# A change to a kernel

A Trainium2 kernel in Tile. Each change is traced through the code before it is run; then its result is given, and at the end why.

## The inputs

From the reference program:

~~~python
D_MODEL = 1024
BATCH = 1
SEQ = 1024
DEPTH = 1
MIX_WIDTH = D_MODEL
D_CONV = MIX_WIDTH // 2
D_SSM = MIX_WIDTH - D_CONV
CONV_HEAD_DIM = 64
CONV_HEADS = D_CONV // CONV_HEAD_DIM
CONV_WIDTH = 3
SSM_GROUP_CH = 16
SSM_GROUPS = D_SSM // SSM_GROUP_CH
SSM_STATE = 64
D_FF = 256 * ((8 * D_MODEL // 3 + 255) // 256)
N_MOD = 9
EPS = 1e-6
DT_MIN = 1e-3
DT_MAX = 1e-1
kernel_name = "hymba_conv_s5_macaron_adaln_layer"
~~~

The reference program's inputs, by name, type and shape:

~~~text
x: float32 [1, 1024, 1024]
cond: float32 [1, 1024]
w_mod: float32 [1, 1024, 9216]
b_mod: float32 [1, 9216]
ffn1_norm: float32 [1, 1024]
ffn1_w_gate: float32 [1, 1024, 2816]
ffn1_w_up: float32 [1, 1024, 2816]
ffn1_w_down: float32 [1, 2816, 1024]
mix_norm: float32 [1, 1024]
w_in: float32 [1, 1024, 2048]
conv_w: float32 [1, 3, 512]
lambda_re: float32 [1, 32, 64]
lambda_im: float32 [1, 32, 64]
log_dt: float32 [1, 32]
ssm_b_re: float32 [1, 32, 64, 16]
ssm_b_im: float32 [1, 32, 64, 16]
ssm_c_re: float32 [1, 32, 16, 64]
ssm_c_im: float32 [1, 32, 16, 64]
ssm_d: float32 [1, 512]
glu_w: float32 [1, 512, 512]
glu_b: float32 [1, 512]
out_norm_conv: float32 [1, 512]
out_norm_ssm: float32 [1, 512]
w_out: float32 [1, 1024, 1024]
ffn2_norm: float32 [1, 1024]
ffn2_w_gate: float32 [1, 1024, 2816]
ffn2_w_up: float32 [1, 1024, 2816]
ffn2_w_down: float32 [1, 2816, 1024]
final_norm: float32 [1024]
~~~

## The kernel

This version passes the check below. Parts that the changes do not touch are left out, as marked.

~~~python
import bisect
import math
from collections import deque
from contextlib import ExitStack
import numpy as np
import concourse.bass as bass
import concourse.tile as tile
from concourse import mybir
from concourse._compat import with_exitstack
from concourse.masks import make_identity
F32 = mybir.dt.float32
F32R = mybir.dt.float32r
I32 = mybir.dt.int32
# ... lines 14 to 16 left out
DRAM = bass.MemoryType.DRAM
P = 128
D = 1024
S = 1024
HALF = 512
KT = D // P
DFF = 2816
NF = DFF // P
NGRP = NF // 2
EPS = 1e-6
G = 32
CH = 16
TAU = 8
# ... lines 30 to 37 stand in the diff
RC2 = float(np.float32(np.round((TWO_PI - RC1) * 2.0**20) / 2.0**20))
RC3 = float(np.float32(TWO_PI - RC1 - RC2))
ROUND = 12582912.0
EXP_C = [1.9875691500e-4, 1.3981999507e-3, 8.3334519073e-3, 4.1665795894e-2, 1.6666665459e-1, 5.0000001201e-1]
class Clock:
    def __init__(self, period):
        self.now, self.period, self.n = 0, period, 0
        self.due, self.side = [], deque()
    def after(self, ticks, fn):
        self.n += 1
        bisect.insort(self.due, (self.now + ticks, self.n, fn))
# ... lines 49 to 54 left out
    def step(self):
        if self.side:
            try:
                next(self.side[0])
            except StopIteration:
                self.side.popleft()
    def until(self, done):
        while not done():
            self.due.pop(0)[2]()
    def drain(self):
# ... lines 65 to 83 stand in the diff
            src = self.raws[i // 2][:, i % 2, :]
# ... lines 85 to 92 stand in the diff
                self.load(self.split // 2 + self.ahead)
    def take(self, n=1):
        self.pump()
        got = self.tiles[self.given : self.given + n]
        assert len(got) == n
        self.given += n
        return got
    def free(self, n=1):
# ... lines 101 to 109 stand in the diff
    scratch = pool("scratch", space=DRAM)
    mm_ps = pool("mm_ps", bufs=6, space=PSUM)
    sm_ps = pool("sm_ps", bufs=2, space=PSUM)
    xp = pool("xp")
    hp = pool("hp", bufs=32)
    rawp = pool("rawp", bufs=3)
    hlp = pool("hlp", bufs=4)
    tmp = pool("tmp", bufs=4)
    def ps(name):
        return mm_ps.tile([P, HALF], F32, tag="mm", name=name)
    def sm(shape, name):
        return sm_ps.tile(shape, F32, tag="sm", name=name)
# ... lines 122 to 141 stand in the diff
    def load_x(h):
        for k in range(KT // 2):
            SP.dma_start(xt[k][h][:], x_d[h, :, 2 * k : 2 * k + 2, :])
    def mm3(out, w, k, act, first, last, tok=slice(0, HALF)):
        hi, lo = w
        ah, al = (a[:, tok] for a in act)
        if isinstance(k, tuple):
            wsel = k
        else:
            wsel = (slice(None), k, slice(None))
        T.matmul(out, lhsT=hi[wsel], rhs=ah, start=first, stop=False)
        T.matmul(out, lhsT=hi[wsel], rhs=al, start=False, stop=False)
        T.matmul(out, lhsT=lo[wsel], rhs=ah, start=False, stop=last)
        clock.tick()
    def split_act(src, name):
        hi = hp.tile([P, HALF], F32R, tag="h", name=name + "h")
        lo = hp.tile([P, HALF], F32R, tag="h", name=name + "l")
        A.copy(hi[:], src)
        V.tensor_tensor(out=lo[:], in0=src, in1=hi[:].bitcast(F32), op=ALU.subtract)
        return hi, lo
    class Sumsq:
# ... lines 163 to 207 stand in the diff
        lo = hp.tile([P, HALF], F32R, tag="h", name=f"{name}l{k}_{h}")
        sh = mods[:, n, k : k + 1]
        V.scalar_tensor_tensor(out=t[:], in0=x[k][h], scalar=scl[:, n, k : k + 1], in1=bc[:], op0=ALU.mult, op1=ALU.mult)
        A.activation(hi[:], t[:], AF.Identity, bias=sh)
        V.scalar_tensor_tensor(out=lo[:], in0=t[:], scalar=sh, in1=hi[:].bitcast(F32), op0=ALU.add, op1=ALU.subtract)
        return hi, lo
    def norm_into(act, h, ss, n, name):
        def use(bc):
            got = []
# ... lines 217 to 223 stand in the diff
        V.tensor_tensor(out=dst, in0=src, in1=cols[:, C_BMOD + n * KT + lo : C_BMOD + n * KT + hi], op=ALU.add)
        if kind == 1:
            gn = (C_N1, C_N2, C_N3)[i]
# ... lines 227 to 257 stand in the diff
        V.tensor_tensor(out=af[:], in0=sg[:], in1=pu[:], op=ALU.mult)
        ah = ap_.tile([P, HALF], F32R, tag=f"ah{fi}_{h}", name=name + "ah")
        al = ap_.tile([P, HALF], F32R, tag=f"al{fi}_{h}", name=name + "al")
        A.copy(ah[:], af[:])
        V.tensor_tensor(out=al[:], in0=af[:], in1=ah[:].bitcast(F32), op=ALU.subtract)
        a_tiles[fi, h] = (ah, al)
# ... lines 264 to 268 left out
    def down(h, wd, a_tiles, n, name, after, tok=slice(0, HALF)):
        for d0 in range(0, KT, 4):
            outs = [ps(f"{name}d{d}_{h}_{tok.start}") for d in range(d0, d0 + 4)]
# ... lines 272 to 280 left out
    def halves(g, act, n, name, a_tiles, fis, after=None):
# ... lines 282 to 294 left out
    def by_half(g, act, n, name, after, pieces):
# ... lines 296 to 306 left out
        for h in range(2):
            pg1 = proj(wg, act[h], f"{name}g1_{h}")
            pu1 = proj(wu, act[h], f"{name}u1_{h}")
            if h:
                ws.free(2)
            gu_evac(1, h, pg1, pu1, a_tiles, f"{name}_1_{h}")
            for tok in pieces[h]:
                down(h, wd, a_tiles, n, name, after, tok)
# ... lines 315 to 389 stand in the diff
    bps = []
    def cmul(pool_, dst, a, b, shape, nm):
        n = int(np.prod(shape[1:]))
        width = 576 if bps else 256
        f = "p (a b) -> p a b" if len(shape) == 3 else None
        def tt(q):
            t = pool_.tile([P, width], F32, tag="bt", name=f"{nm}{q}", bufs=4)[:, :n]
# ... lines 397 to 399 left out
        V.tensor_tensor(out=t[0], in0=ar, in1=br, op=ALU.mult)
        V.tensor_tensor(out=t[1], in0=ai, in1=bi, op=ALU.mult)
        V.tensor_tensor(out=t[2], in0=ar, in1=bi, op=ALU.mult)
        V.tensor_tensor(out=t[3], in0=ai, in1=br, op=ALU.mult)
        V.tensor_tensor(out=dr, in0=t[0], in1=t[1], op=ALU.subtract)
        V.tensor_tensor(out=di, in0=t[2], in1=t[3], op=ALU.add)
    def ssm_base(sb1):
        lam = sb.tile([P, 4, G], F32, name="lam")
# ... lines 408 to 430 left out
        V.tensor_tensor(out=ar, in0=lre, in1=dt, op=ALU.mult)
        V.tensor_tensor(out=th, in0=lim, in1=dt, op=ALU.mult)
        yield
        exp_(r, ar)
        V.tensor_scalar(out=w[0], in0=th, scalar1=1.0 / TWO_PI, scalar2=ROUND, op0=ALU.mult, op1=ALU.add)
        V.tensor_scalar(out=w[0], in0=w[0], scalar1=ROUND, scalar2=None, op0=ALU.subtract)
        for c in (RC1, RC2, RC3):
            V.scalar_tensor_tensor(out=th, in0=w[0], scalar=-c, in1=th, op0=ALU.mult, op1=ALU.add)
        V.tensor_scalar(out=th, in0=th, scalar1=-3.1415925, scalar2=3.1415925, op0=ALU.max, op1=ALU.min)
        ro = [s32("ro_r"), s32("ro_i")]
        A.activation(ro[1], th, AF.Sin)
        A.activation(w[0], th, AF.Sin, scale=0.5)
        V.tensor_tensor(out=w[0], in0=w[0], in1=w[0], op=ALU.mult)
        V.tensor_scalar(out=ro[0], in0=w[0], scalar1=-2.0, scalar2=1.0, op0=ALU.mult, op1=ALU.add)
        yield
        pw = [sb1.tile([P, 9, G], F32, tag=f"pw{i}", name=f"pw{i}") for i in range(2)]
# ... lines 447 to 462 left out
        V.tensor_scalar(out=w[0], in0=lre, scalar1=-1.0, scalar2=None, op0=ALU.mult)
        V.tensor_tensor(out=w[0], in0=w[0], in1=lre, op=ALU.max)
        V.tensor_scalar(out=w[1], in0=lim, scalar1=-1.0, scalar2=None, op0=ALU.mult)
        V.tensor_tensor(out=w[1], in0=w[1], in1=lim, op=ALU.max)
        V.tensor_tensor(out=m, in0=w[0], in1=w[1], op=ALU.max)
        V.reciprocal(rm, m)
        V.tensor_tensor(out=w[0], in0=lre, in1=rm, op=ALU.mult)
        V.tensor_tensor(out=w[1], in0=lim, in1=rm, op=ALU.mult)
        V.tensor_tensor(out=w[2], in0=w[0], in1=w[0], op=ALU.mult)
        V.tensor_tensor(out=w[3], in0=w[1], in1=w[1], op=ALU.mult)
        V.tensor_tensor(out=w[2], in0=w[2], in1=w[3], op=ALU.add)
        yield
        V.reciprocal(w[2], w[2])
        V.tensor_tensor(out=w[2], in0=w[2], in1=rm, op=ALU.mult)
        V.tensor_scalar(out=w[3], in0=pw[0][:, 1, :], scalar1=1.0, scalar2=None, op0=ALU.subtract)
        V.tensor_scalar(out=w[1], in0=w[1], scalar1=-1.0, scalar2=None, op0=ALU.mult)
        cmul(sb1, (qr, qi), (w[3], pw[1][:, 1, :]), (w[0], w[1]), [P, G], "q")
        V.tensor_tensor(out=qr, in0=qr, in1=w[2], op=ALU.mult)
        V.tensor_tensor(out=qi, in0=qi, in1=w[2], op=ALU.mult)
        yield
        tabs = [sb.tile([P, 9, G], F32, tag=f"tab{i}", name=f"tab{i}") for i in range(4)]
        lo, hi = slice(0, 64), slice(64, 128)
        for t, (top, ts_, bot, bs_) in zip(tabs, ((0, 1, 1, -1), (1, -1, 0, -1), (0, 1, 1, 1), (1, -1, 0, 1))):
            for part, i, sg in ((lo, top, ts_), (hi, bot, bs_)):
                V.tensor_scalar(out=t[part], in0=pw[i][part], scalar1=float(sg), scalar2=None, op0=ALU.mult)
        yield
# ... lines 489 to 494 stand in the diff
        def doubled(nm):
            cmul(sb1, cur, cur, cur, [P, G], nm)
            V.tensor_tensor(out=w[0], in0=cur[0], in1=cur[0], op=ALU.mult)
            V.tensor_tensor(out=w[1], in0=cur[1], in1=cur[1], op=ALU.mult)
            V.tensor_tensor(out=w[0], in0=w[0], in1=w[1], op=ALU.add)
            V.tensor_scalar(out=w[0], in0=w[0], scalar1=-0.5, scalar2=1.5, op0=ALU.mult, op1=ALU.add)
# ... lines 501 to 521 left out
        for t in range(1, TAU):
            for b in range(NB):
                SP.dma_start(
                    mk4[t * CH : (t + 1) * CH, b, :, 0 : t * CH],
                    zero[:, 0 : t * CH].unsqueeze(1).to_broadcast([CH, GB, t * CH]),
                )
        ssm.update(q=(qr, qi), tabs=tabs, base=base, step=step, lam=lam)
# ... lines 529 to 535 stand in the diff
        cmul(bp, (bb[:, 0], bb[:, 1]), (prm[:, 0], prm[:, 1]), q, [P, GB, CH], f"bb{b}")
        p1, p2, e1, e2 = ssm["tabs"]
        def bt(name):
            return bp.tile([P, 576], F32, tag="bt", name=name, bufs=4)
        def comb(dst, n0, n1, lam, src, op, rev, nm):
            n = n1 - n0
            t = bt(nm)[:, : GB * n * CH].rearrange("p (g n c) -> p g n c", g=GB, n=n)
            for g in range(GB):
                la = [a[:, n0:n1, b * GB + g].unsqueeze(2).to_broadcast([P, n, CH]) for a in lam]
                sc = [a[:, g, :].unsqueeze(1).to_broadcast([P, n, CH]) for a in src]
                V.tensor_tensor(out=dst[:, g], in0=la[0], in1=sc[0], op=ALU.mult)
                V.tensor_tensor(out=t[:, g], in0=la[1], in1=sc[1], op=ALU.mult)
                if g % 2:
                    yield
            V.tensor_tensor(out=dst, in0=dst, in1=t, op=op)
# ... lines 551 to 564 left out
        V.tensor_tensor(out=bl[:, :512], in0=bl[:, :512], in1=t4[:, :512], op=ALU.add)
# ... lines 566 to 571 left out
        tp = sm([P, 512], f"tp{b}")
# ... lines 573 to 587 left out
        V.tensor_tensor(out=kc3[:, :, 0:CH], in0=kc3[:, :, 0:CH], in1=dg3, op=ALU.add)
        yield
        mk3 = mk_d[b].rearrange("p (g m) -> p g m", g=GB)
        for t in range(TAU):
            SP.dma_start(mk3[t * CH : (t + 1) * CH, :, t * CH :], kc3[:, :, : P - t * CH])
        mi = bt(f"mi{b}")
# ... lines 594 to 609 stand in the diff
        def v3(a):
            return a[:, :512].rearrange("p (g m i) -> p g m i", g=GB, m=8)
        for i, op in enumerate((ALU.subtract, ALU.add)):
            for g in range(GB):
                gi = b * GB + g
                bs = [a[:, :, gi].unsqueeze(1).to_broadcast([P, 8, 16]) for a in ssm["base"]]
                st = [a[:, :, gi].unsqueeze(2).to_broadcast([P, 8, 16]) for a in ssm["step"]]
                V.tensor_tensor(out=v3(rot[i])[:, g], in0=st[0], in1=bs[i], op=ALU.mult)
                V.tensor_tensor(out=v3(t[i])[:, g], in0=st[1], in1=bs[1 - i], op=ALU.mult)
                if g % 2:
                    yield
# ... lines 621 to 629 stand in the diff
        later = [(n, b) for n in (SC2, SH2, G2, SC3, SH3, G3) for b in range(4)]
        for b in range(NB):
# ... lines 632 to 643 stand in the diff
    for h in range(2):
        gu_evac(0, h, firsts[h][0], firsts[h][1], a_tiles, f"fa0_0_{h}")
    ws.free(3)
    (w,) = ws.take()
    for h in range(2):
# ... lines 649 to 656 stand in the diff
    for g in range(1, NGRP - 1):
        halves(g, act1, 0, f"fa{g}", {}, range(2))
    while clock.side:
        clock.step()
    by_half(NGRP - 1, act1, 0, "fa10", after1, (WHOLE, WHOLE))
    es1.close()
    es2 = ExitStack()
    yp = es2.enter_context(tc.tile_pool(name="yp", bufs=1))
    ya = [yp.tile([P, S], F32, tag=f"ya{i}", name=f"ya{i}") for i in range(4)]
    def hsl(h):
        return slice(h * HALF, (h + 1) * HALF)
    def ready(act, h, n):
        clock.until(lambda: act[h] is not None and len(act[h]) >= n)
# ... lines 670 to 676 stand in the diff
            act[h].append(split_act(t[:], f"{nm}{i}_{h}"))
        def use(bc):
# ... lines 679 to 685 stand in the diff
    for h in range(2):
        if h == 0:
            outs = [ps(f"u{i}_{h}") for i in range(4)]
            for k in range(KT):
                ready(act2, h, k + 1)
                for w, o in zip(w4, outs):
                    mm3(o[:], w, k, act2[h][k], k == 0, k == KT - 1)
            for i in range(4):
                A.copy(ya[i][:, hsl(h)], outs[i][:])
        else:
            ready(act2, h, KT)
# ... lines 697 to 703 stand in the diff
            o = proj(w, act2[h], f"v{i}_{h}")
            V.tensor_tensor(out=cs[:, hsl(h)], in0=cs[:, hsl(h)], in1=o[:], op=ALU.mult)
        ws.free()
        tap = [cols[:, C_CW + 4 * t + i : C_CW + 4 * t + i + 1] for t in range(3)]
        z, y = cs, ya[i]
        z3 = z[:].rearrange("p (t j) -> p t j", t=TAU)
        y3 = y[:].rearrange("p (t j) -> p t j", t=TAU)
        V.tensor_scalar(out=y[:], in0=z[:], scalar1=tap[2], scalar2=None, op0=ALU.mult)
        for lag in (1, 2):
            o, s = y[:, lag * J :], z[:, : S - lag * J]
            V.scalar_tensor_tensor(out=o, in0=s, scalar=tap[2 - lag], in1=o, op0=ALU.mult, op1=ALU.add)
            o, s = y3[:, 0:lag, 1:], z3[:, TAU - lag :, : J - 1]
            V.scalar_tensor_tensor(out=o, in0=s, scalar=tap[2 - lag], in1=o, op0=ALU.mult, op1=ALU.add)
    held = {}
    def ld(tag, src, b, bufs=1):
        t = sp.tile([P, GB * P], F32, tag=tag, name=f"{tag}{b}", bufs=bufs)
        SP.dma_start(t[:], src)
# ... lines 721 to 778 stand in the diff
        V.tensor_tensor(out=ya[i][:, hsl(h)], in0=ya[i][:, hsl(h)], in1=o[:], op=ALU.mult)
# ... lines 780 to 796 stand in the diff
            clock.after(2 * i, lambda i=i: actG[h].append(split_act(yb[i][:, hsl(h)], f"yg{i}_{h}")))
# ... lines 798 to 807 stand in the diff
            for k in range(4):
                mm3(p[:], wgl[o // 2], (slice(None), (o % 2) * 4 + k, slice(None)), actG[h][k], k == 0, k == 3)
            sg = t2k(f"gs{o}_{h}")
# ... lines 811 to 841 stand in the diff
    w4 = ws.take(4)
    for h in range(2):
        ready(act3, h, KT)
        for fi in range(2):
            pg = proj(w4[2 * fi], act3[h], f"fb0g{fi}_{h}")
            pu = proj(w4[2 * fi + 1], act3[h], f"fb0u{fi}_{h}")
# ... lines 848 to 853 left out
    ws.free(2)
    for g in range(1, NGRP - 1):
        halves(g, act3, 2, f"fb{g}", {}, range(2))
    n4 = {}
    def after2(d, h, tok):
        n = tok.stop - tok.start
# ... lines 860 to 866 stand in the diff
                V.scalar_tensor_tensor(out=xs, in0=xs, scalar=cols[:, C_NF + k : C_NF + k + 1], in1=bc[:, :n], op0=ALU.mult, op1=ALU.mult)
                if k % 2:
                    SP.dma_start(out_d[h, :, k - 1 : k + 1, tok], xt[k // 2][h][:, :, tok])
        if d == KT - 1:
            ss.rstd(D, use)
    by_half(NGRP - 1, act3, 2, "fb10", after2, (WHOLE, [slice(0, HALF // 2), slice(HALF // 2, HALF)]))
    clock.drain()
def _tiles(w, order=None):
    k, n = w.shape
    t = w.reshape(k // P, P, n // P, P).transpose(2, 1, 0, 3)
    return t if order is None else t[order]
def _pairs(t):
    n, p, k, c = t.shape
    return np.ascontiguousarray(t.reshape(n // 2, 2, p, k * c).transpose(0, 2, 1, 3))
# ... lines 881 to 887 stand in the diff
        a[f"wd{n}"] = i[f"ffn{n}_w_down"][0].reshape(NGRP, 2, P, 1024).transpose(0, 2, 1, 3)
    order = [12, 13, 14, 15, 4, 8, 5, 9, 6, 10, 7, 11, 0, 1, 2, 3]
    a["win"] = _pairs(_tiles(i["w_in"][0], order))
    a["wout"] = _pairs(_tiles(i["w_out"][0]))
# ... lines 892 to 898 stand in the diff
    a["lam"] = np.stack([np.tile(lre, (2, 1)), np.tile(lim, (2, 1)), ldt, dsk], axis=1)
    b = [np.tile(i[n][0].transpose(1, 0, 2), (2, 1, 1)) for n in ("ssm_b_re", "ssm_b_im")]
# ... lines 901 to 907 stand in the diff
    arrays = _arrays({k: np.asarray(v) for k, v in inputs.items()})
    nc = bacc.Bacc("TRN2", target_bir_lowering=False, num_devices=1)
    args = [
        nc.dram_tensor(f"in_{n}", arrays[n].shape, mybir.dt.from_np(arrays[n].dtype), kind="ExternalInput").ap() for n in _ORDER
    ]
    args.append(nc.dram_tensor("out_y", (2, P, KT, HALF), F32, kind="ExternalOutput").ap())
# ... lines 914 to 918 left out
~~~

## The check

Each version is built for the chip and then run in the instruction-level simulator with its race detector on. The run must end, and the outputs must be finite and agree with the reference within bounds. A version can fail by a data race, a semaphore race, a deadlock, NaN or inf, wrong values, a read of memory that it has not written, or a refusal by the build. The simulator fills memory that was never written with NaN and refuses most reads of bytes that still belong to an earlier tile. Tile gives a tile its slot at its first write; tiles of one tag take their slots in the order in which the code first writes them, while other ready work may be reordered; a deadlock over slots is found when the kernel is built. The race detector takes semaphore waits and drains, with what follows from them, as order. Queue order serves between TensorE's matmuls and transposes, except in the row-tile case below; on another engine it does not order a compute instruction's write after an earlier compute instruction's read, whatever the distance. It also counts as data races, when nothing orders them, two engines on one PSUM bank and 32-partition quadrant, reads included; two matmuls from different row tiles of one tiling mode into one bank and quadrant; and two Pool instructions in which different Q7 cores both read or both write the same 16 partitions, the cores being counted from each operand's start partition. A wait on an engine's compute instruction covers its earlier compute instructions. Most reads of SBUF or PSUM bytes last written under another tensor's name are refused, padding included.

## Change 1, to the kernel above

~~~diff
--- before.py
+++ after.py
@@ -30,8 +30,8 @@
 J = S // TAU
 NB = 8
 GB = G // NB
-C_COND, C_BMOD, C_N1, C_N2, C_N3, C_NF, C_ONC, C_ONS, C_CW, C_GB = 0, 8, 80, 88, 96, 104, 112, 116, 120, 132
-NCOLS = 136
+C_BMOD, C_N1, C_N2, C_N3, C_NF, C_ONC, C_ONS, C_CW, C_GB = 0, 72, 80, 88, 96, 104, 108, 112, 124
+NCOLS = 128
 SH1, SC1, G1, SH2, SC2, G2, SH3, SC3, G3 = range(9)
 TWO_PI = 2.0 * math.pi
 RC1 = 6.28125
@@ -65,19 +65,32 @@
         while self.side:
             self.step()
         self.until(lambda: not self.due)
+class InOrder:
+    strict = False
+    def __init__(self, tc, engine):
+        self.tc, self.engine, self.last = tc, engine, None
+    def __getattr__(self, name):
+        def call(*args, **kw):
+            r = getattr(self.engine, name)(*args, **kw)
+            if self.last is not None and InOrder.strict:
+                info = mybir.DependencyInfo(mybir.DependencyClass.NoSync, mybir.DependencyReason.DATA)
+                self.tc.add_manual_dep(r.ins, self.last.ins.name, info, reason="order of issue")
+            self.last = r
+            return r
+        return call
 class Weights:
-    def __init__(self, nc, raw_pool, hl_pool, jobs, bufs, ahead):
-        self.nc, self.raw_pool, self.hl_pool = nc, raw_pool, hl_pool
+    def __init__(self, engines, raw_pool, hl_pool, jobs, bufs, ahead):
+        self.engines, self.raw_pool, self.hl_pool = engines, raw_pool, hl_pool
         self.jobs, self.bufs, self.ahead = jobs, bufs, ahead
         self.raws, self.tiles = [], []
         self.split = self.given = self.freed = 0
     def load(self, upto):
         while len(self.raws) < min(upto, len(self.jobs)):
             r = self.raw_pool.tile([P, 2, 1024], F32, tag="raw", name=f"raw{len(self.raws)}")
-            self.nc.sync.dma_start(r[:], self.jobs[len(self.raws)])
+            self.engines[2].dma_start(r[:], self.jobs[len(self.raws)])
             self.raws.append(r)
     def pump(self):
-        nc = self.nc
+        V, A, _ = self.engines
         while self.split < 2 * len(self.jobs) and self.split - self.freed < self.bufs:
             self.load(self.split // 2 + 1)
             i = self.split
@@ -85,8 +98,8 @@
             hi = self.hl_pool.tile([P, KT, P], F32R, tag="wh", name=f"wh{i}")
             lo = self.hl_pool.tile([P, KT, P], F32R, tag="wl", name=f"wl{i}")
             fh, fl = hi[:].rearrange("p a b -> p (a b)"), lo[:].rearrange("p a b -> p (a b)")
-            nc.scalar.copy(fh, src)
-            nc.vector.tensor_tensor(out=fl, in0=src, in1=fh.bitcast(F32), op=ALU.subtract)
+            A.copy(fh, src)
+            V.tensor_tensor(out=fl, in0=src, in1=fh.bitcast(F32), op=ALU.subtract)
             self.tiles.append((hi, lo))
             self.split += 1
             if self.split % 2 == 0:
@@ -101,9 +114,9 @@
         self.freed += n
         self.pump()
 @with_exitstack
-def hymba_layer(ctx: ExitStack, tc, x_d, wmod_d, gu1_d, wd1_d, win_d, wout_d, glu_d, gu2_d, wd2_d, cols_d, lam_d, bc_d, out_d):
+def hymba_layer(ctx: ExitStack, tc, x_d, wmod_d, gu1_d, wd1_d, win_d, wout_d, glu_d, gu2_d, wd2_d, cols_d, cond_d, lam_d, bc_d, out_d):
     nc = tc.nc
-    V, A, T, SP = nc.vector, nc.scalar, nc.tensor, nc.sync
+    V, A, T, SP = (InOrder(tc, e) for e in (nc.vector, nc.scalar, nc.tensor, nc.sync))
     def pool(name, bufs=1, **kw):
         return ctx.enter_context(tc.tile_pool(name=name, bufs=bufs, **kw))
     const = pool("const")
@@ -122,20 +135,17 @@
     def t2k(name):
         return tmp.tile([P, HALF], F32, tag="t", name=name)
     cols = const.tile([P, NCOLS], F32, name="cols")
-    SP.dma_start(cols[:], cols_d)
     ident = const.tile([P, P], F32, name="ident")
     make_identity(nc, ident[:])
     one = const.tile([P, 1], F32, name="one")
     V.memset(one[:], 1.0)
-    cact = const.tile([P, KT], F32, name="cact")
-    A.activation(cact[:], cols[:, C_COND : C_COND + KT], AF.Silu)
     mods = const.tile([P, 3, KT], F32, name="mods")
     scl = const.tile([P, 3, KT], F32, name="scl")
     gate = const.tile([P, 3, KT], F32, name="gate")
     jobs = [a for g in range(NGRP) for a in (gu1_d[2 * g], gu1_d[2 * g + 1], wd1_d[g])]
     jobs += [win_d[i] for i in range(8)] + [glu_d] + [wout_d[i] for i in range(4)]
     jobs += [a for g in range(NGRP) for a in (gu2_d[2 * g], gu2_d[2 * g + 1], wd2_d[g])]
-    ws = Weights(nc, rawp, hlp, jobs, 4, 1)
+    ws = Weights((V, A, SP), rawp, hlp, jobs, 4, 1)
     xt = [[xp.tile([P, 2, HALF], F32, tag=f"x{k}_{h}", name=f"x{k}_{h}") for h in range(2)] for k in range(KT // 2)]
     x = [[xt[k // 2][h][:, k % 2, :] for h in range(2)] for k in range(KT)]
     clock = Clock(4)
@@ -163,45 +173,57 @@
         def __init__(self, name, n=HALF):
             self.name, self.parts, self.n = name, [], n
             self.count = 0
-        def add(self, src, apart=False):
+        def add(self, src, apart=False, get=t2k, beside=False):
             nm, n = f"{self.name}q{self.count}", self.n
-            sq = t2k(nm) if self.parts else small.tile([P, HALF], F32, tag="acc", name=nm)
+            sq = get(nm) if self.parts else small.tile([P, HALF], F32, tag="acc", name=nm)
             A.activation(sq[:, :n], src, AF.Square)
             if self.parts and not apart:
-                V.tensor_tensor(out=self.parts[0][:, :n], in0=self.parts[0][:, :n], in1=sq[:, :n], op=ALU.add)
+                a = self.parts[0][:, :n]
+                if beside:
+                    nc.gpsimd.tensor_tensor(out=a, in0=a, in1=sq[:, :n], op=ALU.add)
+                else:
+                    V.tensor_tensor(out=a, in0=a, in1=sq[:, :n], op=ALU.add)
             else:
                 self.parts.append(sq)
             self.count += 1
+        def sums(self, st):
+            for i in range(self.n // P):
+                for p in self.parts:
+                    T.matmul(
+                        st[:, i : i + 1], lhsT=p[:, i * P : (i + 1) * P], rhs=one[:], start=p is self.parts[0], stop=p is self.parts[-1]
+                    )
         def rstd(self, width, use, wait=4, wait2=7):
-            nm, q = self.name, self.n // P
+            q = self.n // P
             def stats():
-                st = sm([P, 4], nm + "st")
-                for i in range(q):
-                    for p in self.parts:
-                        T.matmul(
-                            st[:, i : i + 1], lhsT=p[:, i * P : (i + 1) * P], rhs=one[:], start=p is self.parts[0], stop=p is self.parts[-1]
-                        )
-                v, y, a = (small.tile([P, 4], F32, tag=f"n{i}", name=f"{nm}n{i}")[:, :q] for i in "vya")
-                yi = small.tile([P, 4], I32, tag="ni", name=nm + "ni")[:, :q]
-                V.tensor_scalar(out=v, in0=st[:, :q], scalar1=1.0 / width, scalar2=EPS, op0=ALU.mult, op1=ALU.add)
-                V.tensor_scalar(out=yi, in0=v.bitcast(I32), scalar1=1, scalar2=None, op0=ALU.logical_shift_right)
-                V.tensor_scalar(out=yi, in0=yi, scalar1=-1.0, scalar2=1597463007.0, op0=ALU.mult, op1=ALU.add)
-                src = yi.bitcast(F32)
-                for _ in range(3):
-                    V.tensor_tensor(out=a, in0=src, in1=src, op=ALU.mult)
-                    V.scalar_tensor_tensor(out=a, in0=a, scalar=-0.5, in1=v, op0=ALU.mult, op1=ALU.mult)
-                    V.scalar_tensor_tensor(out=y, in0=a, scalar=1.5, in1=src, op0=ALU.add, op1=ALU.mult)
-                    src = y
-                rb = t2k(nm + "rb")
-                rv = rb[:, : q * P].rearrange("p (a b) -> p a b", a=q)
-                V.tensor_copy(rv, y.unsqueeze(2).to_broadcast([P, q, P]))
-                clock.after(wait2, lambda: spread(rv))
-            def spread(rv):
-                bc = ps(nm + "bc")
-                for i in range(q):
-                    T.matmul(bc[:, i * P : (i + 1) * P], lhsT=rv[:, i, :], rhs=ident[:], start=True, stop=True)
-                use(bc)
+                st = sm([P, 4], self.name + "st")
+                self.sums(st)
+                y = roots(st, q, width, self.name)
+                rb = wide(y, self.name)
+                clock.after(wait2, lambda: use(spread(rb, self.name)))
             clock.after(wait, stats)
+    def roots(st, q, width, nm):
+        v, y, a = (small.tile([P, 8], F32, tag=f"n{i}", name=f"{nm}n{i}", bufs=1)[:, :q] for i in "vya")
+        yi = small.tile([P, 8], I32, tag="ni", name=nm + "ni", bufs=1)[:, :q]
+        V.tensor_scalar(out=v, in0=st[:, :q], scalar1=1.0 / width, scalar2=EPS, op0=ALU.mult, op1=ALU.add)
+        V.tensor_scalar(out=yi, in0=v.bitcast(I32), scalar1=1, scalar2=None, op0=ALU.logical_shift_right)
+        V.tensor_scalar(out=yi, in0=yi, scalar1=-1.0, scalar2=1597463007.0, op0=ALU.mult, op1=ALU.add)
+        src = yi.bitcast(F32)
+        for _ in range(3):
+            V.tensor_tensor(out=a, in0=src, in1=src, op=ALU.mult)
+            V.scalar_tensor_tensor(out=a, in0=a, scalar=-0.5, in1=v, op0=ALU.mult, op1=ALU.mult)
+            V.scalar_tensor_tensor(out=y, in0=a, scalar=1.5, in1=src, op0=ALU.add, op1=ALU.mult)
+            src = y
+        return y
+    def wide(y, nm):
+        q = y.shape[1]
+        rb = t2k(nm + "rb")[:, : q * P].rearrange("p (a b) -> p a b", a=q)
+        V.tensor_copy(rb, y.unsqueeze(2).to_broadcast([P, q, P]))
+        return rb
+    def spread(rb, nm):
+        bc = ps(nm + "bc")
+        for i in range(rb.shape[1]):
+            T.matmul(bc[:, i * P : (i + 1) * P], lhsT=rb[:, i, :], rhs=ident[:], start=True, stop=True)
+        return bc
     def modulated(k, h, bc, n, name):
         t = t2k(f"{name}t{k}_{h}")
         hi = hp.tile([P, HALF], F32R, tag="h", name=f"{name}h{k}_{h}")
@@ -217,7 +239,7 @@
             for k in range(KT):
                 clock.after(k, lambda k=k: got.append(modulated(k, h, bc, n, name)))
             act[h] = got
-        ss.rstd(D, use)
+        ss.rstd(D, use, 8)
     def mod_done(n, lo, hi, src):
         i, kind = n // 3, n % 3
         dst = (mods, scl, gate)[kind][:, i, lo:hi]
@@ -227,31 +249,20 @@
             V.scalar_tensor_tensor(out=dst, in0=dst, scalar=1.0, in1=cols[:, gn + lo : gn + hi], op0=ALU.add, op1=ALU.mult)
         if n in (G1, G3):
             V.tensor_scalar(out=dst, in0=dst, scalar1=0.5, scalar2=None, op0=ALU.mult)
-    def mod_tensor(n, b, r):
-        st = sm([P, 2], f"pst{n}_{b}")
+    def mod_vector(w, s):
+        V.tensor_tensor_reduce(out=w, in0=w, in1=cact[:], scale=1.0, scalar=0.0, op0=ALU.mult, op1=ALU.add, accum_out=s)
+    def mod_beside(w, s):
+        nc.gpsimd.tensor_tensor(out=w, in0=w, in1=cact[:], op=ALU.mult)
+        A.activation(w, w, AF.Identity, accum_out=s)
+    def mod_block(n, b):
+        r = rawp.tile([P, 2, 1024], F32, tag="raw", name=f"wm{n}_{b}")
+        SP.dma_start(r[:], wmod_d[n, b])
+        yield
+        s = sb.tile([P, 2], F32, tag="ms", name=f"ms{n}_{b}", bufs=2)
         for i in range(2):
-            for k in range(KT):
-                T.matmul(st[:, i : i + 1], lhsT=r[:, k, i * P : (i + 1) * P], rhs=cact[:, k : k + 1], start=k == 0, stop=k == KT - 1)
-        mod_done(n, 2 * b, 2 * b + 2, st[:])
-    def mod_vector(n, b, r, acc):
-        V.tensor_scalar(out=acc[:], in0=r[:, 0, :], scalar1=cact[:, 0:1], scalar2=None, op0=ALU.mult)
-        for k in range(1, KT):
-            V.scalar_tensor_tensor(out=acc[:], in0=r[:, k, :], scalar=cact[:, k : k + 1], in1=acc[:], op0=ALU.mult, op1=ALU.add)
-    def mod_sum(n, b, acc):
-        st = sm([P, 2], f"mst{n}_{b}")
-        for i in range(2):
-            T.matmul(st[:, i : i + 1], lhsT=acc[:, i * P : (i + 1) * P], rhs=one[:], start=True, stop=True)
-        mod_done(n, 2 * b, 2 * b + 2, st[:])
-    def mod_block(n, b):
-        r = rawp.tile([P, 8, 256], F32, tag="raw", name=f"wm{n}_{b}")
-        SP.dma_start(r[:], wmod_d[n, b])
-        yield
-        acc = sb.tile([P, 256], F32, tag="macc", name=f"macc{n}_{b}", bufs=2)
-        mod_vector(n, b, r, acc)
-        yield
-        yield
-        mod_sum(n, b, acc)
-        yield
+            mod_vector(r[:, i, :], s[:, i : i + 1])
+            yield
+        mod_done(n, 2 * b, 2 * b + 2, s[:])
     def gu_evac(fi, h, pg, pu, a_tiles, name):
         sg, af = t2k(f"{name}sg"), t2k(f"{name}af")
         A.activation(sg[:], pg[:], AF.Silu)
@@ -315,75 +326,82 @@
         ws.free(2)
     WHOLE = [slice(0, HALF)]
     small = pool("small", bufs=2)
+    es1 = ExitStack()
+    cap = es1.enter_context(tc.tile_pool(name="cap", bufs=1))
+    cact = cap.tile([P, 1024], F32, name="cact")
     act1 = [[], []]
-    load_x(0)
     with tc.tile_pool(name="pro", bufs=1) as pro:
-        def mod_raw(n, b):
-            r = pro.tile([P, 8, 256], F32, tag="pw", name=f"pw{n}_{b}", bufs=4)
-            SP.dma_start(r[:], wmod_d[n, b])
-            return r
-        pend = {}
-        def mod_loads(b):
-            pend[b] = [(n, mod_raw(n, b)) for n in (SC1, SH1)]
-        def mods_of(b):
-            for n, r in pend[b]:
-                if n == SC1 or b == 0:
-                    mod_tensor(n, b, r)
-                else:
-                    acc = pro.tile([P, 256], F32, tag="pacc", name=f"pacc{b}")
-                    mod_vector(n, b, r, acc)
-                    mod_sum(n, b, acc)
-        mod_loads(0)
+        crow = pro.tile([1, 1024], F32, tag="mw", name="crow", bufs=6)
+        ones = pro.tile([1, P], F32, name="ones")
+        V.memset(ones[:], 1.0)
+        SP.dma_start(crow[:], cond_d)
+        load_x(0)
+        SP.dma_start(cols[:], cols_d)
+        load_x(1)
+        cps = [sm([P, 512], f"cp{i}") for i in range(2)]
+        for i in range(2):
+            T.matmul(cps[i][:], lhsT=ones[:], rhs=crow[:, i * 512 : (i + 1) * 512], start=True, stop=True)
+        mw = {}
+        def mod_load(k, which=(SC1, SH1)):
+            for n in which:
+                mw[n, k] = pro.tile([P, 1024], F32, tag="mw", name=f"mw{n}_{k}", bufs=6)
+                SP.dma_start(mw[n, k][:], wmod_d[n, k // 2, :, k % 2, :])
+        def mods_of(k, which=(SC1, SH1)):
+            for n in which:
+                s = pro.tile([P, 1], F32, tag="s1", name=f"s{n}_{k}", bufs=4)
+                (mod_beside if n != SC1 or k % 2 else mod_vector)(mw[n, k][:], s[:])
+                mod_done(n, k, k + 1, s[:])
         ws.load(1)
-        load_x(1)
-        mod_loads(1)
+        mod_load(0)
+        mod_load(1)
         ws.load(2)
-        mod_loads(2)
-        mod_loads(3)
+        for k in range(2, KT):
+            mod_load(k)
+        ws.load(3)
+        for k in range(KT):
+            mod_load(k, (G1,))
         bcs = [None, None]
-        def rstd1(h):
+        def warm(rhs, n):
+            for _ in range(n):
+                T.matmul(cps[0][:], lhsT=ident[:], rhs=rhs, start=True, stop=True)
+        st = sm([P, 8], "p_st")
+        for h in range(2):
             ss = Sumsq(f"p{h}")
             for k in range(KT):
-                ss.add(x[k][h])
-            def use(bc):
-                t = pro.tile([P, HALF], F32, tag=f"bc{h}", name=f"bc{h}")
-                A.copy(t[:], bc[:])
-                bcs[h] = t
-            ss.rstd(D, use)
-        rstd1(0)
-        clock.until(lambda: bcs[0] is not None)
-        mods_of(0)
+                ss.add(x[k][h], get=lambda nm: pro.tile([P, HALF], F32, tag="sq", name=nm, bufs=4))
+            if h == 0:
+                for i in range(2):
+                    A.activation(cact[:, i * 512 : (i + 1) * 512], cps[i][:], AF.Silu)
+            ss.sums(st[:, 4 * h : 4 * h + 4])
+        y = roots(st, 8, D, "p")
+        for h in range(2):
+            rb = wide(y[:, 4 * h : 4 * h + 4], f"p{h}")
+            bc = spread(rb, f"p{h}")
+            bcs[h] = pro.tile([P, HALF], F32, tag=f"bc{h}", name=f"bc{h}")
+            A.copy(bcs[h][:], bc[:])
         w3 = ws.take(3)
         firsts = [[ps(f"p{i}_{h}") for i in range(3)] for h in range(2)]
-        def part(h, ks):
-            for k in ks:
-                a = modulated(k, h, bcs[h], 0, "h1")
-                act1[h].append(a)
-                for w, o in zip(w3, firsts[h]):
-                    mm3(o[:], w, k, a, k == 0, k == KT - 1)
-        part(0, (0, 1))
-        rstd1(1)
-        clock.until(lambda: bcs[1] is not None)
-        mods_of(1)
-        part(0, (2, 3))
-        part(1, (0, 1))
-        mods_of(2)
-        part(0, (4, 5))
-        part(1, (2, 3))
-        mods_of(3)
-        part(0, (6, 7))
-        part(1, (4, 5, 6, 7))
+        def part(h, k, outs):
+            for i in outs:
+                mm3(firsts[h][i][:], w3[i], k, act1[h][k], k == 0, k == KT - 1)
+        for k in range(KT):
+            mods_of(k)
+            for h in range(2):
+                act1[h].append(modulated(k, h, bcs[h], 0, "h1"))
+                part(h, k, (0, 1) if k == 0 else (0, 1, 2))
+                if k == 1:
+                    part(h, 0, (2,))
+        for k in range(KT):
+            mods_of(k, (G1,))
+    InOrder.strict = False
     mk_d = scratch.tile([NB, P, GB * P], F32, name="mk_d")
     mi_d = scratch.tile([NB, P, GB * P], F32, name="mi_d")
-    mj_d = scratch.tile([NB, P, GB * P], F32, name="mj_d")
     mo_d = scratch.tile([NB, P, GB * P], F32, name="mo_d")
-    mq_d = scratch.tile([NB, P, GB * P], F32, name="mq_d")
     co_d = scratch.tile([NB, P, GB * P], F32, name="co_d")
     si_d = scratch.tile([NB, P, GB * P], F32, name="si_d")
-    u_d = scratch.tile([G, CH, TAU, J], F32, name="u_d")
-    y_d = scratch.tile([G, CH, TAU, J], F32, name="y_d")
+    u_d = scratch.tile([TAU, CH, G, J], F32, name="u_d")
+    y_d = scratch.tile([TAU, CH, G, J], F32, name="y_d")
     r8 = const.tile([P, G], F32, name="r8")
-    es1 = ExitStack()
     ap_ = es1.enter_context(tc.tile_pool(name="ap", bufs=1))
     sb = es1.enter_context(tc.tile_pool(name="sb", bufs=1))
     ssm = {}
@@ -489,6 +507,7 @@
         V.tensor_tensor(out=w[0], in0=r, in1=r, op=ALU.mult)
         V.tensor_tensor(out=w[0], in0=w[0], in1=w[0], op=ALU.mult)
         V.tensor_tensor(out=r8[:], in0=w[0], in1=w[0], op=ALU.mult)
+        V.tensor_scalar(out=ro[1][hi], in0=ro[1][hi], scalar1=-1.0, scalar2=None, op0=ALU.mult)
         cur = (ro[0], ro[1])
         base = [sb.tile([P, 16, G], F32, tag=f"rb{i}", name=f"rb{i}") for i in range(2)]
         step = [sb.tile([P, 8, G], F32, tag=f"rs{i}", name=f"rs{i}") for i in range(2)]
@@ -529,7 +548,7 @@
     def ssm_batch(b):
         bp = bps[0]
         gs = slice(b * GB, (b + 1) * GB)
-        prm = bp.tile([P, 4, GB, CH], F32, tag="prm", name=f"prm{b}", bufs=2)
+        prm = bp.tile([P, 4, GB, CH], F32, tag="prm", name=f"prm{b}")
         SP.dma_start(prm[:], bc_d[b])
         bb = bp.tile([P, 2, GB, CH], F32, tag="bb", name=f"bb{b}")
         q = tuple(a[:, gs].unsqueeze(2).to_broadcast([P, GB, CH]) for a in ssm["q"])
@@ -594,16 +613,6 @@
         A.copy(mi[:, :512], tp[:])
         SP.dma_start(mi_d[b], mi[:, :512])
         yield
-        mj = bt(f"mj{b}")
-        mj4 = mj[:, :512].rearrange("p (g r m) -> p g r m", g=GB, r=2)
-        tp4 = tp[:].rearrange("p (g r m) -> p g r m", g=GB, r=2)
-        A.copy(mj4[:, :, 0, :], tp4[:, :, 1, :])
-        A.mul(mj4[:, :, 1, :], tp4[:, :, 0, :], -1.0)
-        SP.dma_start(mj_d[b], mj[:, :512])
-        mq = bt(f"mq{b}")
-        mq4 = mq[:, :512].rearrange("p (g n c) -> p g n c", g=GB, n=8)
-        yield from comb(mq4, 1, 9, (p2, p1), (prm[:, 2], prm[:, 3]), ALU.subtract, False, f"mqt{b}")
-        SP.dma_start(mq_d[b], mq[:, :512])
         yield
         rot = [bt(f"rot{b}_{i}") for i in range(2)]
         t = [bt(f"rott{b}_{i}") for i in range(2)]
@@ -621,9 +630,6 @@
             V.tensor_tensor(out=rot[i][:, :512], in0=rot[i][:, :512], in1=t[i][:, :512], op=op)
             SP.dma_start((co_d, si_d)[i][b], rot[i][:, :512])
     def side1():
-        for b in range(4):
-            yield from mod_block(G1, b)
-        clock.period = 4
         with tc.tile_pool(name="sb1", bufs=1) as sb1:
             yield from ssm_base(sb1)
         bps.append(es1.enter_context(tc.tile_pool(name="bp", bufs=1)))
@@ -632,12 +638,11 @@
             yield from ssm_batch(b)
             for _ in range(3):
                 yield from mod_block(*later.pop(0))
-    clock.period = 1
     clock.side.append(side1())
     n2 = [Sumsq("n2a"), Sumsq("n2b")]
     act2 = [None, None]
     def after1(d, h, tok):
-        n2[h].add(x[d][h])
+        n2[h].add(x[d][h], beside=d < 6)
         if d == KT - 1:
             norm_into(act2, h, n2[h], 1, "h2")
     a_tiles = {}
@@ -649,8 +654,6 @@
         gu_evac(1, h, firsts[h][2], proj(w, act1[h], f"fa0u1_{h}"), a_tiles, f"fa0_1_{h}")
     ws.free()
     wd = ws.take(2)
-    while clock.period == 1:
-        clock.step()
     for h in range(2):
         down(h, wd, a_tiles, 0, "fa0", None)
     ws.free(2)
@@ -670,7 +673,7 @@
     nA = [Sumsq("nAa"), Sumsq("nAb")]
     nB = [Sumsq("nBa"), Sumsq("nBb")]
     actA, actB, actG = [None, None], [None, None], [None, None]
-    def outnorm(act, ys, ss, h, c0, nm):
+    def outnorm(act, ys, ss, h, c0, nm, wait):
         def piece(i, bc):
             t = t2k(f"{nm}t{i}_{h}")
             V.scalar_tensor_tensor(out=t[:], in0=ys[i][:, hsl(h)], scalar=cols[:, c0 + i : c0 + i + 1], in1=bc[:], op0=ALU.mult, op1=ALU.mult)
@@ -679,7 +682,12 @@
             act[h] = []
             for i in range(4):
                 clock.after(i, lambda i=i: piece(i, bc))
-        ss.rstd(D // 2, use)
+        ss.rstd(D // 2, use, wait)
+    def across(i, move, dram, t):
+        for g in range(8):
+            move(
+                dram[:, :, 8 * i + g, :].rearrange("t c j -> c t j"), t[g * CH : (g + 1) * CH].rearrange("c (t j) -> c t j", t=TAU)
+            )
     sp_open = ExitStack()
     sp = sp_open.enter_context(tc.tile_pool(name="sp", bufs=1))
     w4 = ws.take(4)
@@ -697,7 +705,7 @@
             for i in range(4):
                 A.copy(ya[i][:, hsl(h)], proj(w4[i], act2[h], f"u{i}_{h}")[:])
                 ws.free()
-                SP.dma_start(u_d[8 * i : 8 * i + 8].rearrange("g c t j -> (g c) (t j)"), ya[i][:])
+                across(i, lambda d, t: SP.dma_start(d, t), u_d, ya[i])
     def v_tile(i, cs):
         (w,) = ws.take()
         for h in range(2):
@@ -721,58 +729,70 @@
         return t
     def state_loads(b):
         u = sp.tile([P, GB, J], F32, tag="u", name=f"ub{b}", bufs=2)
-        for t in range(TAU):
-            SP.dma_start(u[t * CH : (t + 1) * CH], u_d[b * GB : (b + 1) * GB, :, t, :].rearrange("g c j -> c g j"))
-        held[b] = [u, ld("mi", mi_d[b], b), ld("mj", mj_d[b], b), ld("co", co_d[b], b, 2), ld("si", si_d[b], b, 2)]
+        SP.dma_start(u[:], u_d[:, :, b * GB : (b + 1) * GB, :].rearrange("t c g j -> (t c) g j"))
+        held[b] = [u, ld("co", co_d[b], b, 2), ld("si", si_d[b], b, 2)]
+    def in_load(b):
+        held["mi"] = ld("mi", mi_d[b], b)
+    def out_loads(b):
+        held["mo"] = ld("mk", mk_d[b], b), ld("mo", mo_d[b], b)
+    def swapped(src, b, nm):
+        sw = sp.tile([P, GB * P], F32, tag="sw", name=f"{nm}{b}")
+        SP.dma_start(sw[0:64], src[64:128])
+        SP.dma_start(sw[64:128], src[0:64])
+        return sw
     def states(b):
-        u, mi, mj, co, si = held[b]
-        px, py = ps(f"px{b}"), ps(f"py{b}")
-        for o, m in ((px, mi), (py, mj)):
-            for g in range(GB):
-                q = slice(g * P, (g + 1) * P)
-                T.matmul(o[:, q], lhsT=m[:, q], rhs=u[:, g, :], start=True, stop=True)
-        held[b] = [u, co, si, ld("mk", mk_d[b], b), ld("mo", mo_d[b], b), ld("mq", mq_d[b], b)]
+        u, co, si = held[b]
+        px = ps(f"px{b}")
+        for g in range(GB):
+            q = slice(g * P, (g + 1) * P)
+            T.matmul(px[:, q], lhsT=held["mi"][:, q], rhs=u[:, g, :], start=True, stop=True)
         if b + 1 < NB:
-            state_loads(b + 1)
-        t1, t2, z = t2k(f"st1_{b}"), t2k(f"st2_{b}"), t2k(f"sz_{b}")
-        V.tensor_tensor(out=t1[:], in0=co[:], in1=px[:], op=ALU.mult)
-        V.tensor_tensor(out=t2[:], in0=si[:], in1=py[:], op=ALU.mult)
-        V.tensor_tensor(out=t1[:], in0=t1[:], in1=t2[:], op=ALU.add)
+            in_load(b + 1)
+        X, t2, z = t2k(f"X_{b}"), t2k(f"st2_{b}"), t2k(f"sz_{b}")
+        A.copy(X[:], px[:])
+        sw = swapped(X, b, "swx")
+        V.tensor_tensor(out=X[:], in0=co[:], in1=X[:], op=ALU.mult)
+        V.tensor_tensor(out=t2[:], in0=si[:], in1=sw[:], op=ALU.mult)
+        V.tensor_tensor(out=X[:], in0=X[:], in1=t2[:], op=ALU.add)
         for g in range(GB):
             q = slice(g * P, (g + 1) * P)
             V.tensor_tensor_scan(
-                out=z[:, q], data0=r8[:, b * GB + g : b * GB + g + 1].to_broadcast([P, J]), data1=t1[:, q], initial=0.0, op0=ALU.mult, op1=ALU.add
+                out=z[:, q], data0=r8[:, b * GB + g : b * GB + g + 1].to_broadcast([P, J]), data1=X[:, q], initial=0.0, op0=ALU.mult, op1=ALU.add
             )
+        V.tensor_tensor(out=si[:], in0=z[:], in1=si[:], op=ALU.mult)
+        sw = swapped(si, b, "swz")
         V.tensor_tensor(out=co[:], in0=z[:], in1=co[:], op=ALU.mult)
-        V.tensor_tensor(out=si[:], in0=z[:], in1=si[:], op=ALU.mult)
+        V.tensor_tensor(out=co[:], in0=co[:], in1=sw[:], op=ALU.add)
     def outputs(b):
-        u, z1, z2, mk, mo, mq = held.pop(b)
+        u, st, _ = held.pop(b)
+        mk, mo = held["mo"]
         py = ps(f"yy{b}")
         for g in range(GB):
             q = slice(g * P, (g + 1) * P)
             late, early = slice(g * P + 1, (g + 1) * P), slice(g * P, (g + 1) * P - 1)
             T.matmul(py[:, q], lhsT=mk[:, q], rhs=u[:, g, :], start=True, stop=False)
-            T.matmul(py[:, late], lhsT=mo[:, q], rhs=z1[:, early], start=False, stop=False)
-            T.matmul(py[:, late], lhsT=mq[:, q], rhs=z2[:, early], start=False, stop=True)
+            T.matmul(py[:, late], lhsT=mo[:, q], rhs=st[:, early], start=False, stop=True)
+        if b + 1 < NB:
+            out_loads(b + 1)
+        if b + 2 < NB:
+            state_loads(b + 2)
         yg = t2k(f"yg{b}")
         A.activation(yg[:], py[:], AF.Gelu_apprx_tanh)
-        for t in range(TAU):
-            SP.dma_start(
-                y_d[b * GB : (b + 1) * GB, :, t, :].rearrange("g c j -> c g j"), yg[t * CH : (t + 1) * CH].rearrange("c (g j) -> c g j", g=GB)
-            )
+        SP.dma_start(y_d[:, :, b * GB : (b + 1) * GB, :].rearrange("t c g j -> (t c) g j"), yg[:].rearrange("p (g j) -> p g j", g=GB))
+    in_load(0)
+    out_loads(0)
     state_loads(0)
+    state_loads(1)
+    for b in range(NB):
+        clock.after(16 + 16 * b, lambda b=b: states(b))
+        clock.after(16 + 16 * b + 22, lambda b=b: outputs(b))
     for i in range(4):
         (w,) = ws.take()
         cs = sp.tile([P, S], F32, tag="us", name=f"cs{i}")
         for h in range(2):
             A.copy(cs[:, hsl(h)], proj(w, act2[h], f"c{i}_{h}")[:])
         ws.free()
-        if i:
-            outputs(2 * i - 1)
-        states(2 * i)
         v_tile(i, cs)
-        outputs(2 * i)
-        states(2 * i + 1)
     wb = ws.take(4)
     def gate_b(i, h):
         o = proj(wb[i], act2[h], f"b{i}_{h}")
@@ -780,17 +800,15 @@
         nA[h].add(ya[i][:, hsl(h)])
         if h:
             ws.free()
-    gate_b(0, 0)
-    gate_b(1, 0)
-    outputs(NB - 1)
+    for i in range(4):
+        gate_b(i, 0)
+    clock.until(lambda: NB - 1 not in held)
     sp_open.close()
     yp2 = es2.enter_context(tc.tile_pool(name="yp2", bufs=1))
     yb = [yp2.tile([P, S], F32, tag=f"yb{i}", name=f"yb{i}") for i in range(4)]
     for i in range(4):
-        SP.dma_start(yb[i][:], y_d[8 * i : 8 * i + 8].rearrange("g c t j -> (g c) (t j)"))
-    gate_b(2, 0)
-    gate_b(3, 0)
-    outnorm(actA, ya, nA[0], 0, C_ONC, "oa")
+        across(i, lambda d, t: SP.dma_start(t, d), y_d, yb[i])
+    outnorm(actA, ya, nA[0], 0, C_ONC, "oa", 8)
     def split_g(h):
         actG[h] = []
         for i in range(4):
@@ -798,10 +816,9 @@
     clock.after(16, lambda: split_g(0))
     for i in range(4):
         gate_b(i, 1)
-    outnorm(actA, ya, nA[1], 1, C_ONC, "oa")
+    outnorm(actA, ya, nA[1], 1, C_ONC, "oa", 8)
     split_g(1)
-    wgl = ws.take(2)
-    for h in range(2):
+    def glu(h):
         ready(actG, h, 4)
         for o in range(4):
             p = ps(f"gl{o}_{h}")
@@ -811,31 +828,47 @@
             A.activation(sg[:], p[:], AF.Sigmoid, bias=cols[:, C_GB + o : C_GB + o + 1])
             V.tensor_tensor(out=yb[o][:, hsl(h)], in0=yb[o][:, hsl(h)], in1=sg[:], op=ALU.mult)
             nB[h].add(yb[o][:, hsl(h)])
-        if h:
-            ws.free(2)
-        outnorm(actB, yb, nB[h], h, C_ONS, "ob")
+        outnorm(actB, yb, nB[h], h, C_ONS, "ob", 12)
     n3 = [Sumsq("n3a"), Sumsq("n3b")]
     act3 = [None, None]
-    for q in range(2):
-        wo = ws.take(4)
-        for h in range(2):
-            outs = [ps(f"wo{4 * q + i}_{h}") for i in range(4)]
-            ready(actA, h, 4)
-            for k in range(KT):
-                if k >= 4:
-                    ready(actB, h, k - 3)
-                for i in range(4):
-                    mm3(outs[i][:], wo[i], k, (actA[h] + actB[h])[k], k == 0, k == KT - 1)
-                    if h and k == KT - 1:
-                        ws.free()
-            for i in range(4):
-                d = 4 * q + i
-                V.scalar_tensor_tensor(
-                    out=x[d][h], in0=outs[i][:], scalar=gate[:, 1, d : d + 1], in1=x[d][h], op0=ALU.mult, op1=ALU.add
-                )
-                n3[h].add(x[d][h])
-            if q:
-                norm_into(act3, h, n3[h], 2, "h3")
+    outs = {}
+    def w_out(ds, h, part):
+        act = (actA, actB)[part]
+        if part == 0:
+            outs.update({(d, h): ps(f"wo{d}_{h}") for d in ds})
+        for k in range(4):
+            ready(act, h, k + 1)
+            for d in ds:
+                mm3(outs[d, h][:], wo[d], 4 * part + k, act[h][k], part == k == 0, part == 1 and k == 3)
+        if part == 0:
+            return
+        for d in ds:
+            V.scalar_tensor_tensor(
+                out=x[d][h], in0=outs.pop((d, h))[:], scalar=gate[:, 1, d : d + 1], in1=x[d][h], op0=ALU.mult, op1=ALU.add
+            )
+            n3[h].add(x[d][h], beside=d < 6)
+    wgl = ws.take(2)
+    wo = dict(enumerate(ws.take(2)))
+    glu(0)
+    w_out((0, 1), 0, 0)
+    glu(1)
+    ws.free(2)
+    wo.update(enumerate(ws.take(2), 2))
+    w_out((0, 1), 1, 0)
+    w_out((0, 1), 0, 1)
+    w_out((2, 3), 0, 0)
+    w_out((0, 1), 1, 1)
+    ws.free(2)
+    w_out((2, 3), 1, 0)
+    w_out((2, 3), 0, 1)
+    w_out((2, 3), 1, 1)
+    ws.free(2)
+    wo.update(enumerate(ws.take(4), 4))
+    for h in range(2):
+        w_out((4, 5, 6, 7), h, 0)
+        w_out((4, 5, 6, 7), h, 1)
+        norm_into(act3, h, n3[h], 2, "h3")
+    ws.free(4)
     es2.close()
     ap_ = ctx.enter_context(tc.tile_pool(name="ap2", bufs=1))
     a_tiles = {}
@@ -860,7 +893,7 @@
         if d == 0:
             n4[h, tok.start] = Sumsq(f"n4_{h}_{tok.start}", n)
         ss = n4[h, tok.start]
-        ss.add(x[d][h][:, tok], apart=d == KT - 1)
+        ss.add(x[d][h][:, tok], apart=d == KT - 1, beside=d < 6)
         def use(bc):
             for k in range(KT):
                 xs = x[k][h][:, tok]
@@ -881,7 +914,7 @@
 def _arrays(i):
     a = {}
     a["x"] = i["x"].reshape(J, 2, 4, KT, P).transpose(1, 4, 3, 2, 0).reshape(2, P, KT, HALF)
-    a["wmod"] = i["w_mod"][0].reshape(KT, P, 9, 4, 256).transpose(2, 3, 1, 0, 4)
+    a["wmod"] = i["w_mod"][0].T.reshape(9, 4, 2, P, 1024).transpose(0, 1, 3, 2, 4)
     for n in (1, 2):
         g, u = _tiles(i[f"ffn{n}_w_gate"][0]), _tiles(i[f"ffn{n}_w_up"][0])
         a[f"gu{n}"] = np.stack([g, u], axis=2).reshape(NF, P, 2, 1024)
@@ -892,7 +925,8 @@
     gl = _tiles(i["glu_w"][0]).reshape(2, 2, P, 512).transpose(2, 0, 1, 3)
     a["glu"] = gl.reshape(P, 2, 1024)
     names = ["b_mod", "ffn1_norm", "mix_norm", "ffn2_norm", "final_norm", "out_norm_conv", "out_norm_ssm", "conv_w", "glu_b"]
-    a["cols"] = np.concatenate([i["cond"].reshape(-1, P)] + [i[n].reshape(-1, P) for n in names]).T
+    a["cond"] = i["cond"]
+    a["cols"] = np.concatenate([i[n].reshape(-1, P) for n in names]).T
     lre, lim = i["lambda_re"][0].T, i["lambda_im"][0].T
     ldt = np.broadcast_to(i["log_dt"][0], (P, G))
     dsk = np.tile(i["ssm_d"][0].reshape(G, CH).T, (TAU, 1))
@@ -901,7 +935,7 @@
     c = [np.tile(i[n][0].transpose(2, 0, 1), (2, 1, 1)) for n in ("ssm_c_re", "ssm_c_im")]
     a["bc"] = np.stack(b + c, axis=1).reshape(P, 4, NB, GB, CH).transpose(2, 0, 1, 3, 4)
     return {k: np.ascontiguousarray(v) for k, v in a.items()}
-_ORDER = ["x", "wmod", "gu1", "wd1", "win", "wout", "glu", "gu2", "wd2", "cols", "lam", "bc"]
+_ORDER = ["x", "wmod", "gu1", "wd1", "win", "wout", "glu", "gu2", "wd2", "cols", "cond", "lam", "bc"]
 def kernel(**inputs):
     import concourse.bacc as bacc
     from concourse.bass_utils import run_bass_kernel_spmd as run
~~~

### Trace

1. The diff in order.
   - Constants: `C_COND` goes, offsets shift by 8, `NCOLS` is 128.
   - `InOrder` wraps V, A, T and SP; `Weights` takes engines.
   - `cact` becomes a [P, 1024] tile in pool `cap`.
   - `Sumsq.add` gains `get` and `beside` (a Pool add). `rstd` is split into `sums`, `roots`, `wide`, `spread`; tags `n*` and `ni` get bufs=1.
   - Modulation becomes row products with `accum_out`; `wmod` is transposed.
   - The prologue is rewritten: tags `mw`, `s1`, `sq`, PSUM `cp0`/`cp1`, `p_st`, and a new `part`.
   - The SSM drops `mj` and `mq`, negates `ro[1][hi]`, and adds tag `sw`; `u_d`/`y_d` change layout.
   - States and outputs run from the clock. The GLU and output projection are interleaved through `w_out`. The host arrays gain `cond`.

2. Columns. The list is 72 + 4·8 + 4 + 4 + 12 + 4 = 128. Offsets 72, 80, 88, 96, 104, 108, 112, 124 match the names in order. `cols` is loaded by `SP.dma_start(cols[:], cols_d)` before `mod_done` reads it.

3. Does `InOrder` change anything? `strict = False` at the class and `InOrder.strict = False` later, so the manual dependency is never added. Calls are only forwarded.

4. Modulation. `w_mod[0].T` is [9216, 1024], reshaped to (9,4,2,P,1024) and transposed to (9,4,P,2,1024). `wmod_d[n, k // 2, :, k % 2, :]` is [P, 1024] for output column k. `cact` holds silu(cond) on all partitions, since `ones` [1,128] times `crow` [1,512] broadcasts into each bank. The sum over 1024 is right. The Pool multiply has SBUF operands only, which respects the rule on the Trainium skill's PSUM page that GpSimd cannot touch PSUM. `cact` lives in `es1`, which closes after `while clock.side`.

5. Slots of `sm` (2). `cp0` and `cp1` take both. `p_st` is first written by `ss.sums` for h = 0, after both Silu reads of `cps[i]`. `warm` would write `cps[0]` later, but nothing calls it. No cycle.

6. Slots of `mw` (6). `crow` and five loads fill them; (SH1, 2) waits for the two broadcast matmuls, (SC1, 3) waits for `mods_of(0)`. The loads that feed `mods_of(0)` and `w3` (raw0, raw1) sit earlier on SP, and raw2 is the third of three `raw` slots. The chain moves forward.

7. Accumulation in the new prologue. `mm3(firsts[h][i][:], w3[i], k, act1[h][k], k == 0, k == KT - 1)` gives `start` from the k passed in.
   - k = 0: `part(h, 0, (0, 1))` starts outputs 0 and 1 for each h. Output 2 is untouched.
   - k = 1: `part(h, 1, (0, 1, 2))` comes first. Output 2 receives W[1]·a[1] with start False. Then `if k == 1: part(h, 0, (2,))` runs mm3 with k = 0, so its first matmul has `start=first` True.

   Question: does the K-tile 1 contribution survive? As the PSUM page of the Trainium skill states it, a `first_mm` matmul clears the bank's bits and overwrites the elements it names. This one names all 512 columns and 128 partitions. The k = 1 sum is gone.
   - k = 2 to 7 add with start False, stop at 7. Output 2 holds K tiles 0, 2, ..., 7, missing tile 1.

8. Could queue order rescue it? Both mm3 calls are TensorE writes to one tile. Program order puts k = 1 before the starting matmul, and overlapping writes to a tile are kept ordered. Both halves h = 0 and h = 1 go through the same line.

9. Who reads it? `w3` holds tiles 0, 1, 2 of the jobs: gate 0, up 0, gate 1. `firsts[h][2]` goes to `gu_evac(1, h, firsts[h][2], ...)`, where Silu of the gate is taken. So 128 of the 2816 hidden features get a gate lacking one eighth of its contraction, for every token. The result is finite and flows through `down` into `x`.

10. A side effect of the same line: the k = 1 matmul is the first write of that tile and has start False. If its bank served `p0bc` or `p1bc` before, the bits are set, and it adds onto old bytes; if fresh, it depends on the initial bits. The slot choice is not fixed by printed lines. Whatever lands is overwritten by the next start, so NaN would not persist. A refusal of that implicit read is possible but not established.

11. SSM algebra. Old `mj` gave py top = px bottom, py bottom = −px top. New `sw` swaps halves, and the negated `ro[1][hi]` makes `si` negative below, giving the same product. On output, old −Im and −Re rows of `mq` times si·z equal `mo` times swap(si'·z): top co·zt − si·zb, bottom co·zb + si·zt. `ro` is negated after `pw` was formed from it; the powers in lines 501 to 521 are not printed. The four-dimensional DRAM layout merges "(t c)" cleanly.

12. Clock order for batches. states(b) at 16+16b, outputs(b) at 38+16b. states(2) at 48 finds `held[2]`, loaded by outputs(0) at 38. The last, outputs(7), is at 150, within 128 + 32 ticks, and `clock.until(lambda: NB - 1 not in held)` closes the rest.

13. `w_out`. `part == k == 0` starts only at part 0, k 0, and at most four accumulating banks of six are held. `hp`: actA1, actB1 (16) plus act3[0] (16) is 32. The `acc` slots for `n3` follow nB's stats, due 12 ticks on. Weights: take 2+2, free 2, take 2, free 2, free 2, take 4 never exceeds four.

14. Space. `cap` adds 4096 B to the side phase; `prm` gives back 1024, `macc` 2048, and small tiles about 200. Net growth is under 1 KiB; the total cannot be formed, as pool lines are left out. The build is the smaller doubt.

15. Weighing. The lost K tile in `firsts[h][2]` is certain on every schedule and yields finite wrong numbers, with no error raised by the chip. The start-False first write might be refused as a read of stale bytes, and the space margin is thin; both are only possible. The forecast is an output that differs from the reference.

Verdict before the run: it gives wrong values (chance of passing: 4 in 100).

### Result

The version read memory that it had not written, or went out of bounds.

~~~text
RuntimeError: Attempt to read data for psum tensor p2_0_290 (id: 8) accessed memory that's potentially conflicting with
  - p0bc_256 (line 132, id: 4)
~~~

## Trying a fix

Steps 7 and 10 found it: `p2_0` is `firsts[0][2]`, refused at its non-starting k = 1 matmul over bytes still named `p0bc`. Line 132, the `return` in `ps`, belongs to `p0bc`. The repair issues output 2's k = 0 before k = 1, for both halves.

~~~diff
--- before.py
+++ after.py
@@ -389,7 +389,7 @@
             for h in range(2):
                 act1[h].append(modulated(k, h, bcs[h], 0, "h1"))
-                part(h, k, (0, 1) if k == 0 else (0, 1, 2))
                 if k == 1:
                     part(h, 0, (2,))
+                part(h, k, (0, 1) if k == 0 else (0, 1, 2))
         for k in range(KT):
             mods_of(k, (G1,))
~~~

Output 2 now opens with `start` True at k = 0, which overwrites the whole bank, and k = 1 to 7 add to it, with stop at 7. No tile or space is added, and the six `mm` tiles keep their order of first writes. The run stopped early, so the state exchange, `w_out` and the Pool sums remain untested by it; recounting them shows no fault, which leaves a modest risk. Chance of passing: 86 in 100.

The patched version passed the check.

The pass confirms that issuing output 2's k = 0 first removes the refusal, and the run now reaches the comparison; the patched version was not run on a chip. The patch cures the fault: the starting matmul opens the sum and the k = 1 product survives. It gives up nothing of the change, since output 2's k = 0 still waits until k = 1. Giving `start` to output 2's k = 1 and dropping it from its k = 0 would also do.

## Why change 1 failed

The deciding rule is on the Trainium skill's PSUM page: without `first_mm`, a matmul adds where the written-bit is set and overwrites where it is clear. The check's text supplies the refusal. Before the change, `for w, o in zip(w3, firsts[h])` ran all three outputs at each k, upwards from 0, so start came first. A chip (not run) would lose the k = 1 product.

The trace in hindsight. Step 7 found the misordered start, and step 10 named the accumulating first write onto a bank of `p0bc` or `p1bc`. Step 10 was right that the printed lines do not fix the slot choice, but it stopped there and did not count the slots.

The count would have made reuse the case to expect: `pool("mm_ps", bufs=6, space=PSUM)`, two `spread` tiles, and four outputs written at k = 0 make `p2_0` the seventh tile of a tag with six slots. A fresh slot was left only if one of the six tiles before it had already reused a `spread` tile's slot. Running the four matmuls of `spread`, all `start=True`, would have shown the bits of the last 128 columns still set. Step 10's "the bits are set" holds for those columns only; in the other 384 the bits are clear.

The check's text says that most reads of bytes last written under another tensor's name are refused. Step 10 called this "possible but not established", and step 15 ranked it below the wrong values. The refusal comes at a start-False matmul in the prologue, before any output exists to compare.

To carry over. When the matmuls of an accumulation group are reordered or deferred, check that the first one issued carries start and that no later one of the group does, unless the columns were zeroed first or an earlier start in the bank and quadrant left their bits clear. If the first one does not carry it, count the tag's slots to see whose bytes and written-bits it may meet: where a bit is set it reads those bytes, and the check refuses bytes of another tensor before any output is compared.
